# A change to a kernel

A Trainium2 kernel in raw Bass. Each change is traced through the code before it is run; then its result is given, and at the end why.

## The inputs

From the reference program:

~~~python
D_MODEL = 1024
BATCH = 1
SEQ = 512
DEPTH = 1
HEAD_DIM = 64
A_Q_HEADS = 8
A_KV_HEADS = 2
A_WINDOW = 128
B_GROUPS = ((128, 1), (512, 4), (2048, 16))
B_HEADS_PER_GROUP = 8
A_WIDTH = A_Q_HEADS * HEAD_DIM
B_WIDTH = B_HEADS_PER_GROUP * HEAD_DIM
N_BRANCHES = 2
N_BUCKETS = 32
MAX_DISTANCE = 1024
REL_HEADS = A_Q_HEADS + len(B_GROUPS) * B_HEADS_PER_GROUP
PROJ_SIZES = (A_WIDTH, A_KV_HEADS * HEAD_DIM, A_KV_HEADS * HEAD_DIM,
              len(B_GROUPS) * B_WIDTH, len(B_GROUPS) * B_WIDTH, len(B_GROUPS) * B_WIDTH,
              A_WIDTH, B_WIDTH, N_BRANCHES * D_MODEL)
IN_WIDTH = sum(PROJ_SIZES)
EPS = 1e-6
NEG_INF = -1e30
DEPTH_2 = 2
D_MIX = D_MODEL
A_HEADS = 4
A_WIDTH_2 = A_HEADS * HEAD_DIM
A_CHUNK = 128
B_HEADS = 8
B_DK = 64
B_DV = 64
B_WIDTH_2 = B_HEADS * B_DV
B_CONV = 4
B_CHUNK = 64
C_HEADS = 4
C_DK = 32
C_DV = 64
C_KEY = C_HEADS * C_DK
C_WIDTH = C_HEADS * C_DV
C_RANK = 16
C_TAU = 16.0
C_CHUNK = 64
D_FF = 2816
EPS_2 = 1e-5
def setup_inputs(seed=0):
    out = dict(first_inputs(seed))
    for name, value in second_inputs(seed + 1).items():
        if name != "x":
            out[name + "_2"] = value
    return out
def setup_inputs(seed=0):
    import zlib
    import numpy as np
    out = dict(_drawn_inputs(seed))
    spreads = {}
    factors = {'norm_gain': 8.0,
     'q_norm_a': 8.0,
     'k_norm_a': 8.0,
     'q_norm_b': 8.0,
     'k_norm_b': 8.0,
     'sink_a': 8.0,
     'b_merge': 8.0,
     'sgu_ln_g_2': 8.0,
     'sgu_ln_b_2': 58.326,
     'sgu_b_2': 3.52,
     'gdn_norm_g_2': 2.719,
     'gla_gate_up_2': 3.661,
     'gla_gate_b_2': 8.0,
     'gla_norm_g_2': 5.053}
    for name, (base, spread) in spreads.items():
        noise = np.random.default_rng([zlib.crc32(name.encode()), seed]).standard_normal(out[name].shape)
        drawn = base * np.exp(spread * noise) if base else spread * noise
        out[name] = jnp.asarray(drawn.astype(out[name].dtype))
    for name, factor in factors.items():
        out[name] = (out[name] * factor).astype(out[name].dtype)
    return out
~~~

## The kernel

This version passes the check below. Parts that the changes do not touch are left out, as marked.

~~~python
from contextlib import ExitStack
import numpy as np
import concourse.bass as bass
from concourse import mybir
F32 = mybir.dt.float32
F32R = mybir.dt.float32r
ALU = mybir.AluOpType
ACT = mybir.ActivationFunctionType
AXX = mybir.AxisListType.X
P = 128
TOK = 512
D = 1024
KT = D // P
DFF = 2816
FT = DFF // P
LAYERS = 2
# ... lines 17 to 19 left out
CH = 64
NCH = TOK // CH
PAIRS = 4
UP = 2 * FT // 2
DOWN = 2 * KT
INP = 14
OUTP = KT // 2
PER = 2 * UP + 2 * DOWN + INP + OUTP
OFF_UP1, OFF_DN1 = 0, UP
OFF_IN = UP + DOWN
OFF_OUT = OFF_IN + INP
# ... lines 31 to 38 stand in the diff
ORDER = (0, 2, 1, 3)
VW = (128, 256, 256, 256)
PROJ = 22
# ... lines 42 to 66 left out
def slots():
    steps = [(6, 7), (8, 9), (10, 11)] + [(12 + 3 * i, 13 + 3 * i, 14 + 3 * i) for i in range(13)]
    share, last = {}, {0: -5, 1: -5, 2: -4, 3: -3, 4: -2, 5: -1}
# ... lines 70 to 86 left out
def buckets(rel):
    half, exact, far = 16, 8, 1024
# ... lines 89 to 102 left out
def const_columns():
    at, parts = {}, []
# ... lines 105 to 138 left out
PK_LN, PK_CONV, PK_GN, PK_LAN, PK_ALOG, PK_DT, PK_GB, PK_UP = 0, 48, 96, 97, 98, 99, 100, 104
# ... lines 140 to 144 left out
SIGNALS = {
    "mean_matrix_set": "1 / D is written",
    "apart_pe": "nobody waits for these three: such an increment stands between a wait and",
    "apart_dve": "an instruction that is to carry no wait of its own",
# ... lines 149 to 152 left out
    "x_in": "the input",
    "rel_in": "relative position table",
    "first_params_in": "first block's parameters",
    "layer_params_in": "a layer's parameters",
    "spatial_params_in": "a layer's spatial gating parameters",
    "stored": "the output is in DRAM",
# ... lines 159 to 166 stand in the diff
    "ln_shift": "the mean of the first four tiles",
    "ln_shifted": "a tile less that mean",
    "ln_square": "a shifted tile's square",
    "ln_square_sum": "added to the sum of squares",
# ... lines 171 to 184 stand in the diff
    "conv_first": "first tap (ScalarE)",
    "conv_tap": "a further tap (VectorE)",
    "conv_silu": "silu of two tiles",
    "head_square": "squares of a tile",
# ... lines 189 to 280 left out
def program(nc, stream, pk, sg, consts, bias_consts, rel, p1, x_in, out):
    with ExitStack() as ctx:
# ... lines 283 to 286 left out
        def sb(name, kb, shape, dt=F32):
            return nc.alloc_sbuf_tensor_at(name, shape, dt, offset=OFS + int(kb * K1))
        OFS = (nc.sbuf_base + 31) // 32 * 32
        raw = sb("raw", 0, [P, 2, 2048])
        wh = sb("wh", 16, [P, 2, 2048], F32R)
        wl = sb("wl", 32, [P, 2, 2048], F32R)
        x = sb("x", 48, [P, KT, TOK])
        xh = sb("xh", 64, [P, KT, TOK], F32R)
        xl = sb("xl", 80, [P, KT, TOK], F32R)
        hh = sb("hh", 96, [P, FT, TOK], F32R)
        hl = sb("hl", 140, [P, FT, TOK], F32R)
        silu_t = sb("sg_t", 184, [P, 2, TOK])
        hidden = sb("hf", 188, [P, 2, TOK])
        zacc = sb("zacc", 184, [P, TOK])
# ... lines 301 to 307 stand in the diff
        qkv = sb("qkv", 96, [P, 12, TOK])
        qT, kT, vT = qkv[:, 0:4, :], qkv[:, 4:8, :], qkv[:, 8:12, :]
        kN = sb("kN", 120, [P, PAIRS, NCH, CH])
        vN = sb("vN", 128, [P, PAIRS, NCH, CH])
        pT = sb("pT", 136, [P, PAIRS, NCH, CH])
        LT = sb("LT", 144, [P, PAIRS, NCH, CH])
# ... lines 314 to 331 left out
        cqk = sb("cqk", 152, [P, 2, TOK])
        cr = sb("cr", 156, [P, 2, TOK])
        cv = sb("cv", 160, [P, 4, 256])
# ... lines 335 to 337 left out
        pA = sb("pA", 120, [P, 4, 4, CH])
        kdA = sb("kdA", 124, [P, 4, P])
        stA = sb("stA", 126, [P, NCH, CH])
# ... lines 341 to 347 left out
        ps = nc.alloc_psum_tensor("ps", [P, 8, TOK], F32)
# ... lines 349 to 352 left out
        shift_ps, mean_ps, col_ps, rstd_ps = (ps[:, b, :] for b in (4, 5, 6, 7))
# ... lines 354 to 382 left out
        def C(name):
            a, w = CONST_AT[name]
            return const[:, a:a + w]
        sel = C("sel").rearrange("p (a b) -> p a b", a=PAIRS)
        seln = C("seln").rearrange("p (a b) -> p a b", a=2)
        def bc(v, n=NCH):
            return v.unsqueeze(1).to_broadcast([P, n, v.shape[1]])
        def col(v):
            return v.unsqueeze(2).to_broadcast([P, v.shape[1], CH])
        def chunks(v):
            return v.rearrange("p (c t) -> p c t", t=CH)
# ... lines 394 to 406 stand in the diff
        def n_evac(l, p, off):
            n = (min(off, OFF_DN1) + (max(off - OFF_IN, 0) if off <= OFF_DN2 else OFF_DN2 - OFF_IN)) // 2
            if p:
                n += max(min(off, OFF_IN) - OFF_DN1, 0) // 2 + max(off - OFF_DN2, 0) // 2
            return l * (E0_PER + p * 2 * KT) + BASE_E + n
        def c_no(l, off):
            return l * PER + BASE + off
        def eps_col(name):
# ... lines 415 to 428 stand in the diff
                    pe.wait_ge(evac[0], n_evac(l, 0, OFF_IN) + IN_ROWS // 2 + 1)
                    te.matmul(ps[:, 4, :], params[64:80, PK_UP:PK_UP + P], rows[64:80, :], start=True, stop=True).then_inc(s["gla_logits"], 1)
                if j == IN_Z:
                    pe.wait_ge(s["spatial_pool"], l * 3 + 3)
                    for a in range(2):
                        for t in range(4):
                            for b in range(2):
                                h = 2 * a + b
                                mm = te.matmul(ps[64 * b:64 * b + 64, 6 + a, t * P:(t + 1) * P], av[:, t, 64 * h:64 * h + 64],
                                               sgw[:, h, :], start=True, stop=True)
                        mm.then_inc(s["spatial_pe"], 1)
        def in_products_act(l, act, round_chunk):
# ... lines 441 to 443 left out
            for j in range(INP):
                p = j % 2
                n = c_no(l, OFF_IN) + j
                act.wait_ge(s["chunk_used"], n + 1)
                if j in into:
                    dst, fn = into[j]
# ... lines 450 to 453 left out
                    ac.activation(dst[:, :, :], src, fn).then_inc(evac[p], 1)
# ... lines 455 to 572 left out
                dve.sem_inc(s["apart_dve"], 1)
# ... lines 574 to 579 left out
        def norm_squares(act, tiles, n0, first=False, t0=0):
# ... lines 581 to 584 left out
        def norm_roots(act, tiles, n0, scale, eps, first=False, t0=0):
# ... lines 586 to 596 left out
        def heads_norm_pe(pe, n_tiles, n0, first=False):
            for t in range(n_tiles):
# ... lines 599 to 602 left out
                nc.tensor.matmul(ps[:, 6 + t % 2, :], C("head_mean"), tmp[:, t % 2, :], start=True, stop=True).then_inc(s["head_ms"], 1)
# ... lines 604 to 617 left out
            return [qkv[:, t, :] for t in range(8)]
        def o_tiles():
# ... lines 620 to 625 stand in the diff
            for p in range(2):
                pe.wait_ge(evac[p], n_evac(l, p, OFF_IN) + INP // 2)
            pe.wait_ge(s["gla_dve"], l * 16 + 6)
            for c in range(NCH):
# ... lines 630 to 641 left out
            for c in range(NCH):
                b, t = 64 * (c % 2), c // 2
                for h in range(4):
                    mm = te.matmul(ps[32 * h:32 * h + 32, 6 + c % 2, t * CH:(t + 1) * CH], kdA[b:b + 64, t, 32 * h:32 * h + 32],
                                   cv[b:b + 64, t, 64 * h:64 * h + 64], start=True, stop=True)
            mm.then_inc(s["gla_pe"], 1)
            pe.wait_ge(s["gla_dve"], l * 16 + 16)
# ... lines 649 to 657 stand in the diff
            pe.sem_inc(s["apart_pe"], 1)
            for src, b0 in ((kT, 0), (vT, 4)):
                for pr in range(PAIRS):
                    for c in range(NCH):
# ... lines 662 to 806 left out
        def mixer_pool(l, pool):
            gp = nc.gpsimd
# ... lines 809 to 951 left out
        def own(v, r):
# ... lines 953 to 969 left out
        def rest(pool, n, p):
            pool.wait_ge(s["chunk_hi"], n + 1)
            pool.wait_ge(s["chunk_lo"], n)
            nc.gpsimd.tensor_tensor(wl[:, p, :], raw[:, p, :], wh[:, p, :].bitcast(F32), ALU.subtract).then_inc(s["chunk_lo"], 1)
        def block1_pool(pool):
            gp = nc.gpsimd
            pool.dma_start(rel_table[0:32, :], rel).then_inc(s["rel_in"], 16)
            pool.dma_start(params1[:, :], p1).then_inc(s["first_params_in"], 16)
            for k in range(KT):
                pool.wait_ge(s["h_tile_hi"], k + 1)
                gp.tensor_tensor(xl[:, k, :], h_new[:, k % 4, :], xh[:, k, :].bitcast(F32), ALU.subtract).then_inc(s["h_tile_lo"], 1)
# ... lines 981 to 995 left out
            for pr in range(PAIRS):
                pool.wait_ge(s["y_weighted"], 4 * pr + 4)
                gp.tensor_tensor(group_out[:, 1, pr, :], group_out[:, 1, pr, :], group_out[:, 2, pr, :], ALU.add).then_inc(s["y_sum"], 1)
                pool.wait_ge(s["y_sum"], 2 * pr + 1)
                gp.tensor_tensor(group_out[:, 1, pr, :], group_out[:, 1, pr, :], group_out[:, 3, pr, :], ALU.add).then_inc(s["y_sum"], 1)
                for b in range(2):
                    k = 2 * pr + b
                    pool.wait_ge(s["y_hi"], k + 1)
                    gp.tensor_tensor(yl[:, 4 * b + pr, :], group_out[:, b, pr, :], yh[:, 4 * b + pr, :].bitcast(F32), ALU.subtract).then_inc(s["y_lo"], 1)
            for f in range(4):
                pool.wait_ge(s["merge_hi"], f + 1)
# ... lines 1007 to 1013 stand in the diff
            def first_chunk(p):
                act.wait_ge(landed[p], 16)
                ac.activation(wh[:, p, :], raw[:, p, :], ACT.Copy).then_inc(s["chunk_hi"], 1)
# ... lines 1017 to 1024 left out
            ac.activation(bsq[:, 2, :], ps[:, 5, :], ACT.Sqrt, bias=eps_col("eps_l2")).then_inc(s["rms_x"], 1)
            first_chunk(1)
            for k in range(KT):
                act.wait_ge(s["h_tile"], k + 1)
                ac.activation(xh[:, k, :], h_new[:, k % 4, :], ACT.Copy).then_inc(s["h_tile_hi"], 1)
            def copy_out(j):
                c, t = divmod(j, 2)
                kind, a = tile_kind(j)
                act.wait_ge(s["chunk_used"] if t else s["tile_done"], c + 1)
                src = ps[:, j % 2, :]
                if kind == "v":
                    w, col = VW[ORDER[a // 4]], v_col(a)
                    ac.activation(vg[:, 2 * t:2 * t + 2, col:col + w], src[:, 0:2 * w].rearrange("p (a b) -> p a b", a=2), ACT.Copy).then_inc(s["tile_copied"], 1)
                elif kind == "z":
                    if a == 6:
                        act.wait_ge(s["qk_normed"], len(QK))
                    ac.activation(gate_tile(a), src, ACT.Copy).then_inc(s["tile_copied"], 1)
# ... lines 1042 to 1125 left out
        def block1_dve(dve, rest_chunk):
# ... lines 1127 to 1147 left out
            def normed(m):
                kind, a = tile_kind(QK[m])
                first = a < 4
                dve.wait_ge(s["qk_rstd"], 2 * m + 2)
                dve.wait_ge(s["tile_copied"], QK[m] + 1)
                dst = qg[:, q_slot(a), :] if kind == "q" else kg[:, k_slot(a), :]
                if kind == "q":
                    f = cols[:, 3:4] if first else cols[:, 4:5]
                else:
                    f = params1[:, P1_QN + 1:P1_QN + 2] if first else params1[:, P1_QN + 3:P1_QN + 4]
                ve.scalar_tensor_tensor(out=dst, in0=dst, scalar=f, in1=bsq[:, 2 + m % 2, :], op0=ALU.mult, op1=ALU.mult).then_inc(s["qk_normed"], 1)
# ... lines 1159 to 1256 left out
        def block1_pe(pe):
# ... lines 1258 to 1286 left out
                            mm.then_inc(s["chunk_used"] if t else s["tile_done"], 1)
# ... lines 1288 to 1291 left out
            def h_tiles():
                for j in range(2, TILES):
# ... lines 1294 to 1301 left out
                    if kind == "v":
                        w, r = VW[ORDER[a // 4]], VIEW[ORDER[a // 4]]
                        for tt in (2 * t, 2 * t + 1):
                            dst = ps[:, j % 2, w * (tt % 2):w * (tt % 2) + w]
# ... lines 1306 to 1310 left out
                                        mm.then_inc(s["chunk_used"] if t else s["tile_done"], 1)
# ... lines 1312 to 1318 left out
                                    mm.then_inc(s["chunk_used"] if t else s["tile_done"], 1)
# ... lines 1320 to 1414 left out
            for f in range(4):
# ... lines 1416 to 1426 left out
                for b in range(2):
                    for t in range(2):
                        dst = ps[:, (2 * p if b == 0 else 4 + 2 * (f % 2)) + t, :]
                        mm = features(n + 2, 4, lambda k: yh[:, 4 * b + k, :], lambda k: yl[:, 4 * b + k, :], dst, 1024 * b + t * P, P, 256)
                mm.then_inc(s["chunk_used"], 1)
                n += 3
            for j in range(4):
# ... lines 1434 to 1445 left out
                mm.then_inc(s["chunk_used"], 1)
                n += 1
        @block.sync
        def _(sp):
            sp.dma_start(x[:, :, :], x_in).then_inc(s["x_in"], 16)
            sp.dma_start(raw[:, 0, :], stream[0]).then_inc(landed[0], 16)
            sp.dma_start(const[:, :], consts).then_inc(s["consts_in"], 16)
            sp.dma_start(raw[:, 1, :], stream[1]).then_inc(landed[1], 16)
            sp.dma_start(bias_cst[:, :], bias_consts).then_inc(s["bias_consts_in"], 16)
            with sp.Fori(1, N_CHUNKS // 2) as i:
                for p in range(2):
                    sp.wait_ge(s["chunk_lo"], i * 2 + p - 1)
# ... lines 1458 to 1464 stand in the diff
        def _(pool):
            gp = nc.gpsimd
            def hidden_rest(l, w, i):
                n = l * 22 + w * 11 + i + 1
                pool.wait_ge(s["hidden_hi"], n)
                gp.tensor_tensor(hl[:, bass.ds(i * 2, 2), :], hidden[:, :, :], hh[:, bass.ds(i * 2, 2), :].bitcast(F32), ALU.subtract).then_inc(s["hidden_lo"], 1)
            def down_rests(l, off):
                with pool.Fori(0, KT - 1) as f:
# ... lines 1473 to 1507 stand in the diff
            ac = nc.scalar
            def round_chunk(n, p):
                act.wait_ge(landed[p], (n - p) * 8 + 16)
                act.wait_ge(s["chunk_used"], n - 1)
                ac.activation(wh[:, p, :], raw[:, p, :], ACT.Copy).then_inc(s["chunk_hi"], 1)
            def up(l, w, i, off):
                n = c_no(l, off) + i * 2
                act.wait_ge(s["chunk_used"], n + 1)
                act.wait_ge(evac[1], n_evac(l, 1, off) + i)
                ac.activation(silu_t[:, :, :], ps[:, 0:2, :], ACT.Silu).then_inc(evac[0], 1)
                round_chunk(n + 2, 0)
                act.wait_ge(evac[1], n_evac(l, 1, off) + i + 1)
                ac.activation(hh[:, bass.ds(i * 2, 2), :], hidden[:, :, :], ACT.Copy).then_inc(s["hidden_hi"], 1)
                round_chunk(n + 3, 1)
            def squares(l, w, tiles, evicted=None):
                for k in tiles:
                    n = (l * 3 + w) * 6
                    act.wait_ge(s["ln_shifted"], (l * 3 + w) * 8 + k + 1)
                    if k >= 4:
                        evicted(k)
                    if k >= 3:
                        act.wait_ge(s["ln_square_sum"], n + k - 2)
# ... lines 1530 to 1564 stand in the diff
                    act.wait_ge(evac[1], n_evac(l, 1, off) + k + 1)
                with act.Fori(0, 5) as f:
                    for p in range(2):
                        round_chunk(c_no(l, off) + f * 2 + p + 2, p)
                n = c_no(l, off) + 2
                squares(l, w, (0, 1, 2, 3))
                for f in (5, 6):
                    squares(l, w, (f - 1,), evicted)
                    round_chunk(n + 2 * f, 0)
                    round_chunk(n + 2 * f + 1, 1)
# ... lines 1575 to 1582 stand in the diff
                act.wait_ge(s["layer_params_in"], l * 16 + 16)
                with act.Fori(0, UP // 2) as i:
                    up(l, 0, i, OFF_UP1)
                down(l, 0, OFF_DN1)
                in_products_act(l, act, round_chunk)
                mixer_act(l, act)
                def evicted(k):
                    if k < 6:
                        act.wait_ge(evac[0], n_evac(l, 0, OFF_OUT) + 2)
                    elif k == 6:
                        act.wait_ge(s["out_early_x"], l + 1)
                    else:
                        act.wait_ge(evac[1], n_evac(l, 1, OFF_OUT) + 2)
                n = c_no(l, OFF_OUT) + 2
                round_chunk(n, 0)
                round_chunk(n + 1, 1)
                squares(l, 1, (0, 1, 2, 3))
# ... lines 1600 to 1607 stand in the diff
        @block.vector
        def _(dve):
            ve = nc.vector
            def rest_chunk(n, p):
                dve.wait_ge(s["chunk_hi"], n + 1)
                ve.tensor_tensor(wl[:, p, :], raw[:, p, :], wh[:, p, :].bitcast(F32), ALU.subtract).then_inc(s["chunk_lo"], 1)
            def up(l, w, i, off):
                n = c_no(l, off) + i * 2
                rest_chunk(n + 2, 0)
                dve.wait_ge(s["chunk_used"], n + 2)
                dve.wait_ge(evac[0], n_evac(l, 0, off) + i + 1)
                dve.wait_ge(s["hidden_lo"], l * 22 + w * 11 + i + 1)
                ve.tensor_tensor(hidden[:, :, :], ps[:, 2:4, :], silu_t[:, :, :], ALU.mult).then_inc(evac[1], 1)
                rest_chunk(n + 3, 1)
            def add_sum(l, w, k, m):
                dve.wait_ge(s["z_sum"], l * 27 + w * 9 + m)
                ve.tensor_tensor(zacc[:, :], zacc[:, :], x[:, k, :], ALU.add).then_inc(s["z_sum"], 1)
            def shift(l, w):
                n = l * 3 + w
                dve.wait_ge(s["ln_shift"], n + 1)
                for k in range(KT):
                    ve.scalar_tensor_tensor(out=x[:, k, :], in0=shift_ps, scalar=-2.0, in1=x[:, k, :], op0=ALU.mult, op1=ALU.add).then_inc(s["ln_shifted"], 1)
                dve.wait_ge(s["z_sum"], l * 27 + w * 9 + 5)
                ve.scalar_tensor_tensor(out=zacc[:, :], in0=shift_ps, scalar=-8.0, in1=zacc[:, :], op0=ALU.mult, op1=ALU.add).then_inc(s["z_sum"], 1)
            def add_squares(l, w, tiles):
                n = l * 3 + w
                for k in tiles:
# ... lines 1635 to 1637 left out
                    ve.tensor_tensor(sqacc[:, :], sqacc[:, :], sqt[:, k % 2, :], ALU.add).then_inc(s["ln_square_sum"], 1)
            def down(l, w, off):
                with dve.Fori(0, 2) as i:
                    for q in range(2):
                        f = i * 2 + q
                        dve.wait_ge(s["chunk_used"], c_no(l, off) + i * 4 + q * 2 + 2)
                        xf = x[:, bass.ds(f, 1), :].rearrange("p a t -> p (a t)")
                        ve.scalar_tensor_tensor(out=xf, in0=ps[:, 2 * q, :], scalar=0.5 / ALPHA, in1=xf, op0=ALU.mult, op1=ALU.add).then_inc(evac[1], 1)
                        dve.wait_ge(evac[1], n_evac(l, 1, off) + f + 1)
                        dve.wait_ge(s["z_sum"], l * 27 + w * 9 + f + 1)
                        ve.tensor_tensor(zacc[:, :], zacc[:, :], xf, ALU.add).then_inc(s["z_sum"], 1)
                shift(l, w)
                for f in range(4, KT):
                    dve.wait_ge(s["chunk_used"], c_no(l, off) + f * 2 + 2)
                    dve.wait_ge(s["ln_shifted"], (l * 3 + w) * 8 + f + 1)
                    ve.scalar_tensor_tensor(out=x[:, f, :], in0=ps[:, f % 2 * 2, :], scalar=0.5 / ALPHA, in1=x[:, f, :], op0=ALU.mult, op1=ALU.add).then_inc(evac[1], 1)
                    if f < 7:
                        dve.wait_ge(evac[1], n_evac(l, 1, off) + f + 1)
# ... lines 1656 to 1667 stand in the diff
                ve.tensor_tensor(lncol[:, 1, :], lncol[:, 0, :], lncol[:, 0, :], ALU.mult).then_inc(s["ln_column"], 1)
                dve.wait_ge(s["ln_column"], n * 4 + 2)
# ... lines 1670 to 1708 stand in the diff
            dve.memset(cols[:, 2:3], EPS_L2).then_inc(s["columns_set"], 1)
            dve.memset(exp_a[:, :], 0.0).then_inc(s["columns_set"], 1)
            dve.wait_ge(s["columns_set"], 4)
            dve.sem_inc(s["level_t"], 8)
            block1_dve(dve, rest_chunk)
            with dve.Fori(0, LAYERS) as l:
                dve.wait_ge(s["chunk_lo"], c_no(l, OFF_UP1) + 2)
                dve.sem_inc(s["apart_dve"], 1)
                with dve.Fori(0, UP // 2) as i:
                    up(l, 0, i, OFF_UP1)
# ... lines 1719 to 1725 stand in the diff
                ve.memset(zacc[:, :], 0.0).then_inc(s["z_sum"], 1)
                def add_products(j):
                    p = j % 2
                    dve.wait_ge(s["chunk_used"], c_no(l, OFF_OUT) + j + 1)
                    if j == 2:
                        dve.wait_ge(s["ln_shifted"], l * 24 + 8 + 6)
                    ve.scalar_tensor_tensor(out=x[:, 2 * j:2 * j + 2, :], in0=ps[:, 2 * p:2 * p + 2, :], scalar=1.0 / ALPHA, in1=x[:, 2 * j:2 * j + 2, :], op0=ALU.mult, op1=ALU.add).then_inc(evac[p], 1)
# ... lines 1733 to 1738 stand in the diff
                add_products(2)
                add_squares(l, 1, (1, 2, 3))
                for k, ready in ((6, (s["out_early"], l + 1)), (7, (s["chunk_used"], c_no(l, OFF_OUT) + OUTP))):
                    dve.wait_ge(*ready)
                    dve.wait_ge(s["ln_shifted"], l * 24 + 8 + k + 1)
                    ve.scalar_tensor_tensor(out=x[:, k, :], in0=ps[:, k - 4, :], scalar=1.0 / ALPHA, in1=x[:, k, :], op0=ALU.mult, op1=ALU.add).then_inc(
                        evac[1] if k == 7 else s["out_early_x"], 1)
                    if k == 6:
                        dve.wait_ge(s["out_early_x"], l + 1)
# ... lines 1748 to 1754 stand in the diff
                    up(l, 1, i, OFF_UP2)
# ... lines 1756 to 1762 stand in the diff
            def accumulate(dst, ks, wslice, rh, rl, start, stop):
                steps = []
                for k in ks:
                    steps += [(wh, rh, k), (wh, rl, k), (wl, rh, k)]
                for m, (w, r, k) in enumerate(steps):
                    mm = te.matmul(dst, wslice(w, k), r(k), start=(start and m == 0), stop=(stop and m == len(steps) - 1))
                return mm
            def chunk_t(l, off, i, p, cols=256, order=range(KT), ready=None):
                n = c_no(l, off) + i
                pe.wait_ge(s["chunk_lo"], n + 1)
                if ready:
                    for m, k in enumerate(order):
                        ready(k)
                        for j in range(cols // P):
                            cs = slice(k * cols + j * P, k * cols + (j + 1) * P)
                            for a, (w, r) in enumerate(((wh, xh), (wh, xl), (wl, xh))):
                                mm = te.matmul(ps[:, 2 * p + j, :], w[:, p, cs], r[:, k, :], start=(m == 0 and a == 0), stop=(m == KT - 1 and a == 2))
                    mm.then_inc(s["chunk_used"], 1)
                    return
                for j in range(cols // P):
                    mm = accumulate(ps[:, 2 * p + j, :], range(KT),
                                    lambda w, k: w[:, p, k * cols + j * P:k * cols + (j + 1) * P],
                                    lambda k: xh[:, k, :], lambda k: xl[:, k, :], True, True)
                mm.then_inc(s["chunk_used"], 1)
            def chunk_n(l, off, i, p):
                n = c_no(l, off) + i
                pe.wait_ge(s["chunk_lo"], n + 1)
                for t in range(4):
                    steps = [(xx, w, k) for k in range(KT) for xx, w in ((xh, wh), (xl, wh), (xh, wl))]
                    dst = ps[:, 2 * p + t // 2, 256 * (t % 2):256 * (t % 2) + 256]
                    for m, (a, w, k) in enumerate(steps):
# ... lines 1794 to 1805 stand in the diff
                mm = accumulate(ps[:, 2 * q, :], range(11), lambda w_, k: w_[:, p, k * P:(k + 1) * P],
                                lambda k: hh[:, 11 * p + k, :], lambda k: hl[:, 11 * p + k, :], p == 0, p == 1)
                mm.then_inc(s["chunk_used"], 1)
            def down(l, w, off):
                with pe.Fori(0, 2) as i:
                    for q in range(2):
                        pe.wait_ge(evac[1], n_evac(l, 1, off) + i * 2 + q - 1)
# ... lines 1813 to 1816 left out
                for f in range(4, KT):
                    pe.wait_ge(evac[1], n_evac(l, 1, off) + f - 1)
# ... lines 1819 to 1824 left out
                pe.wait_ge(evac[1], n_evac(l, 1, off) + KT)
            def shift(l, w):
                pe.wait_ge(s["z_sum"], l * 27 + w * 9 + 5)
                te.matmul(shift_ps, C("feat_mean"), zacc[:, :], start=True, stop=True).then_inc(s["ln_shift"], 1)
            def by_token(m, v, first, last):
                for t in range(4):
                    mm = te.matmul(col_ps[:, 4 * m + t:4 * m + t + 1], v[:, t * P:(t + 1) * P], C("feat_mean")[:, 0:1], start=first and m == 0 and t == 0, stop=last and m == 1 and t == 3)
# ... lines 1832 to 1854 stand in the diff
                pe.wait_ge(evac[0], n_evac(l, 0, OFF_DN1))
# ... lines 1856 to 1862 stand in the diff
                    pe.wait_ge(evac[j % 2], n_evac(l, j % 2, OFF_OUT) + j // 2)
                    chunk_t(l, OFF_OUT, j, j % 2, order=order,
                            ready=None if j else lambda k: pe.wait_ge(s["mixed_lo"], l * 8 + order.index(k) + 1))
# ... lines 1866 to 1869 left out
                for j in (2, 3):
                    pe.wait_ge(evac[j % 2], n_evac(l, j % 2, OFF_OUT) + j // 2)
                    pe.wait_ge(s["chunk_lo"], c_no(l, OFF_OUT) + j + 1)
                    mm = out_tile(j, 0, range(KT))
                    if j == 2:
                        shift(l, 1)
                        out_tile(j, 1, range(KT)).then_inc(s["chunk_used"], 1)
                    else:
                        mm.then_inc(s["out_early"], 1)
                        out_tile(j, 1, range(5))
                        sums(l, 1)
# ... lines 1881 to 1887 stand in the diff
                pe.wait_ge(evac[0], n_evac(l, 0, OFF_DN2))
                pe.sem_inc(s["apart_pe"], 1)
                down(l, 2, OFF_DN2)
                norm(l, 2)
# ... lines 1892 to 1959 left out
def lay_out(a):
    parts = first_chunks(a)
# ... lines 1962 to 1986 left out
~~~

## The check

Each version is built for the chip and then run in the instruction-level simulator with its race detector on. The run must end, and the outputs must be finite and agree with the reference within bounds. A version can fail by a data race, a semaphore race, a deadlock, NaN or inf, wrong values, a read of memory that it has not written, or a refusal by the build. The simulator fills memory that was never written with NaN and refuses most reads of bytes that still belong to an earlier tile.

## Change 1, to the kernel above

~~~diff
--- before.py
+++ after.py
@@ -31,8 +31,6 @@
 OFF_UP2 = OFF_OUT + OUTP
 OFF_DN2 = OFF_UP2 + UP
 K1 = 1024
-EARLY, LATE = (0, 1, 2, 3, 4, 6), (5, 7)
-X_ORDER = (0, 1, 2, 3, 5, 4, 7, 6)
 VIEW = (1, 1, 4, 4)
 HALF = (128, 64, 64, 64)
 WIDE = (True, True, False, False)
@@ -159,8 +157,7 @@
     "chunk_hi": "ScalarE has rounded a chunk to its hi part",
     "chunk_lo": "a chunk's lo part is written",
     "chunk_used": "TensorE is through with a chunk",
-    "x_parts_early": "a tile of x's parts, of those VectorE subtracts",
-    "x_parts_late": "and of those GpSimd subtracts",
+    "x_parts": "a tile of x's parts are written",
     "hidden_hi": "two hidden tiles' hi parts",
     "hidden_lo": "and their lo parts",
     "z_sum": "the running sum of z over tiles",
@@ -171,14 +168,12 @@
     "out_early": "the last but one tile of the mixer's product is in PSUM",
     "out_early_x": "and added to x",
     "ln_mean": "mean of the shifted tiles, over all partitions",
-    "ln_mean_sb": "and in SBUF",
+    "half_hi": "ScalarE has rounded the first half of the chunk after a norm",
     "ln_columns": "mean and mean square by token",
     "ln_column": "VectorE's steps on these columns",
     "ln_std": "root by token",
-    "ln_diagonal": "1 / std on the diagonal",
     "ln_rstd": "1 / std over all partitions",
-    "ln_centred": "a tile centred by VectorE",
-    "ln_centred_pool": "and by GpSimd",
+    "ln_centred": "a centred tile",
     "ln_scaled": "a tile times gain / std",
     "ln_x": "ScalarE has written a tile of x",
     "ln_hi": "its hi part",
@@ -301,7 +296,6 @@
         zn = sb("zn", 96, [P, KT, TOK])
         sqacc = sb("sqa", 186, [P, TOK])
         sqt = sb("sqt", 188, [P, 2, TOK])
-        diag = sb("diag", 192, [P, 4, P])
         lncol = sb("lncol", 194, [P, 4, 4])
         const = sb("cst", 196, [P, NC])
         params = sb("pkt", 196 + NC * 4 / K1 + 0.03125, [P, NPK])
@@ -394,13 +388,7 @@
         landed = [sem("landed0"), sem("landed1")]
         evac = [sem("evac0"), sem("evac1")]
         s = {name: sem(name) for name in SIGNALS}
-        xr = [s["x_parts_early"], s["x_parts_late"]]
         block = ctx.enter_context(nc.Block())
-        def parts(k):
-            return xr[k in LATE]
-        def parts_at(l, w, k):
-            own = LATE if k in LATE else EARLY
-            return (l * 3 + w) * len(own) + own.index(k) + 1
         BASE_E = (BASE - MERGE0) // 2
         E0_PER = (OFF_DN1 + OFF_DN2 - OFF_IN) // 2
         N_CHUNKS = BASE + LAYERS * PER + 2
@@ -415,14 +403,14 @@
             k = ("eps_ln", "eps2", "eps_l2").index(name)
             return cols[:, k:k + 1]
         IN_ROWS, IN_CQK, IN_CV, IN_AU, IN_AV, IN_CR, IN_Z = range(6, 13)
-        def in_products_pe(l, pe, chunk_t, chunk_n, ready):
+        def in_products_pe(l, pe, chunk_t, chunk_n):
             te = nc.tensor
-            for j in range(INP):
+            for j in range(2, INP):
                 pe.wait_ge(evac[j % 2], n_evac(l, j % 2, OFF_IN) + j // 2)
                 if j in (IN_CV, IN_AV):
                     chunk_n(l, OFF_IN, j, j % 2)
                 else:
-                    chunk_t(l, OFF_IN, j, j % 2, 128 if j == IN_ROWS else 256, ready=None if j else ready)
+                    chunk_t(l, OFF_IN, j, j % 2, 128 if j == IN_ROWS else 256)
                 if 2 <= j < 6:
                     heads_norm_pe(pe, 2, l * 14 + 2 * (j - 2), first=(j == 2))
                 if j == IN_CQK:
@@ -620,6 +608,8 @@
             return [oT[:, pr, :] for pr in range(PAIRS)]
         def oA_tiles():
             return [oA[:, a, :] for a in range(2)]
+        def gla_at(c, h):
+            return ps[64 * (h % 2):64 * (h % 2) + 64, 2 * (h // 2) + c % 2, c // 2 * CH:(c // 2 + 1) * CH]
         def mixer_pe(l, pe):
             te = nc.tensor
             hn = l * 14
@@ -649,9 +639,11 @@
             for c in range(NCH):
                 b, t = 64 * (c % 2), c // 2
                 for h in range(4):
-                    dst = ps[64 * (h % 2):64 * (h % 2) + 64, 2 * (h // 2) + c % 2, t * CH:(t + 1) * CH]
-                    te.matmul(dst, stA[32 * h:32 * h + 32, c, :], cqk[32 * h:32 * h + 32, 0, c * CH:(c + 1) * CH], start=True, stop=False)
-                    mm = te.matmul(dst, cv[b:b + 64, t, 64 * h:64 * h + 64], pA[b:b + 64, h, t, :], start=False, stop=True)
+                    te.matmul(gla_at(c, h), stA[32 * h:32 * h + 32, c, :], cqk[32 * h:32 * h + 32, 0, c * CH:(c + 1) * CH], start=(t == 0), stop=False)
+            for c in range(NCH):
+                b, t = 64 * (c % 2), c // 2
+                for h in range(4):
+                    mm = te.matmul(gla_at(c, h), cv[b:b + 64, t, 64 * h:64 * h + 64], pA[b:b + 64, h, t, :], start=False, stop=(t == 3))
             mm.then_inc(s["gla_pe"], 1)
             heads_norm_pe(pe, 2, hn + 8)
             pe.wait_ge(s["head_std"], l * 14 + 10)
@@ -1007,7 +999,7 @@
                 gp.tensor_tensor(merge_l[:, 2 * f:2 * f + 2, :], merge[:, 2, :, :], merge_h[:, 2 * f:2 * f + 2, :].bitcast(F32), ALU.subtract).then_inc(s["merge_lo"], 1)
             for k in range(KT):
                 pool.wait_ge(s["x1_hi"], k + 1)
-                gp.tensor_tensor(xl[:, k, :], x[:, k, :], xh[:, k, :].bitcast(F32), ALU.subtract).then_inc(parts(k), 1)
+                gp.tensor_tensor(xl[:, k, :], x[:, k, :], xh[:, k, :].bitcast(F32), ALU.subtract).then_inc(s["x_parts"], 1)
         X_SLOT = (0, 1, 3, 5)
         def block1_act(act, round_chunk):
             ac = nc.scalar
@@ -1458,7 +1450,7 @@
                     sp.dma_start(raw[:, p, :], stream[bass.ds(i * 2 + p, 1)].rearrange("a p n -> (a p) n")).then_inc(landed[p], 16)
             for m in range(4):
                 k = 2 * m
-                sp.wait_ge(s["ln_x"], 24 * LAYERS - KT + max(X_ORDER.index(k), X_ORDER.index(k + 1)) + 1)
+                sp.wait_ge(s["ln_x"], 24 * LAYERS - KT + 2 * m + 2)
                 sp.dma_start(out[:, k:k + 2, :], x[:, k:k + 2, :]).then_inc(s["stored"], 16)
             sp.wait_ge(s["stored"], 4 * 16)
         @block.gpsimd
@@ -1473,35 +1465,20 @@
                     for p in range(2):
                         rest(pool, c_no(l, off) + f * 2 + p + 2, p)
                 rest(pool, c_no(l, off) + DOWN, 0)
-            def norm_pool(l, w, last):
-                n = l * 3 + w
-                pool.wait_ge(s["ln_mean_sb"], n + 1)
-                for k in range(2, 6):
-                    gp.tensor_tensor(x[:, k, :], x[:, k, :], sqt[:, 0, :], ALU.subtract).then_inc(s["ln_centred_pool"], 1)
-                rest(pool, last, 1)
-                for k in LATE:
-                    pool.wait_ge(s["ln_hi"], n * 8 + k + 1)
-                    pool.wait_ge(s["ln_x"], n * 8 + X_ORDER.index(k) + 1)
-                    gp.tensor_tensor(xl[:, k, :], x[:, k, :], xh[:, k, :].bitcast(F32), ALU.subtract).then_inc(parts(k), 1)
             block1_pool(pool)
             pool.sem_inc(s["hidden_lo"], 1)
             with pool.Fori(0, LAYERS) as l:
-                for k in (EARLY[-1], LATE[-1]):
-                    pool.wait_ge(parts(k), parts_at(l, 0, k))
+                pool.wait_ge(s["x_parts"], l * 24 + 8)
                 pool.dma_start(params[:, :], pk[bass.ds(l, 1)].rearrange("a p n -> (a p) n")).then_inc(s["layer_params_in"], 16)
                 with pool.Fori(0, UP // 2) as i:
                     hidden_rest(l, 0, i)
                 down_rests(l, OFF_DN1)
-                norm_pool(l, 0, c_no(l, OFF_DN1) + DOWN + 1)
+                pool.wait_ge(s["ln_x"], l * 24 + 8)
                 pool.dma_start(sgp[:, :], sg[bass.ds(l, 1)].rearrange("a p n -> (a p) n")).then_inc(s["spatial_params_in"], 16)
                 mixer_pool(l, pool)
-                for j in range(OUTP - 1):
-                    rest(pool, c_no(l, OFF_OUT) + j + 2, j % 2)
-                norm_pool(l, 1, c_no(l, OFF_OUT) + OUTP + 1)
                 with pool.Fori(0, UP // 2) as i:
                     hidden_rest(l, 1, i)
                 down_rests(l, OFF_DN2)
-                norm_pool(l, 2, c_no(l, OFF_DN2) + DOWN + 1)
                 pool.wait_ge(s["ln_x"], l * 24 + 24)
         @block.scalar
         def _(act):
@@ -1530,35 +1507,24 @@
                     ac.activation(sqt[:, k % 2, :] if k else sqacc[:, :], x[:, k, :], ACT.Square).then_inc(s["ln_square"], 1)
             def root_table(l):
                 ac.activation(exp_root[:, :], cols[:, 0:1], ACT.Sqrt)
-            def norm(l, w, last):
+            def half(n, h):
+                act.wait_ge(landed[1], (n - 1) * 8 + 16)
+                act.wait_ge(s["chunk_used"], n - 1)
+                c = slice(1024 * h, 1024 * h + 1024)
+                ac.activation(wh[:, 1, c], raw[:, 1, c], ACT.Copy).then_inc(*((s["chunk_hi"], 1) if h else (s["half_hi"], 1)))
+            def norm(l, w):
                 n = l * 3 + w
-                act.wait_ge(s["ln_mean"], n + 1)
-                ac.activation(sqt[:, 0, :], mean_ps, ACT.Copy).then_inc(s["ln_mean_sb"], 1)
                 act.wait_ge(s["ln_column"], n * 4 + 3)
                 ac.activation(lncol[:, 2, :], lncol[:, 1, :], ACT.Sqrt, bias=eps_col("eps_ln")).then_inc(s["ln_std"], 1)
-                round_chunk(last, 1)
                 c = PK_LN + 16 * w + 8
-                def part(k):
+                def whole(k):
+                    ac.activation(x[:, k, :], zn[:, k, :], ACT.Identity, bias=params[:, c + k:c + k + 1]).then_inc(s["ln_x"], 1)
+                for k in range(KT):
                     act.wait_ge(s["ln_scaled"], n * 8 + k + 1)
                     ac.activation(xh[:, k, :], zn[:, k, :], ACT.Identity, bias=params[:, c + k:c + k + 1]).then_inc(s["ln_hi"], 1)
-                def whole(k):
-                    ac.activation(x[:, k, :], zn[:, k, :], ACT.Identity, bias=params[:, c + k:c + k + 1]).then_inc(s["ln_x"], 1)
-                part(0)
-                part(1)
-                whole(0)
-                part(2)
-                whole(1)
-                part(3)
-                whole(2)
-                part(4)
-                whole(3)
-                part(5)
-                whole(5)
-                part(6)
-                whole(4)
-                part(7)
-                whole(7)
-                whole(6)
+                    if k:
+                        whole(k - 1)
+                whole(KT - 1)
                 act.wait_ge(s["ln_x"], n * 8 + 8)
             def down(l, w, off):
                 def evicted(k):
@@ -1575,8 +1541,10 @@
                 squares(l, w, (6,), evicted)
                 round_chunk(n + 14, 0)
                 root_table(l)
+                half(n + 15, 0)
                 squares(l, w, (7,), evicted)
-                norm(l, w, n + 15)
+                half(n + 15, 1)
+                norm(l, w)
             act.wait_ge(s["consts_in"], 16)
             block1_act(act, round_chunk)
             with act.Fori(0, LAYERS) as l:
@@ -1600,8 +1568,10 @@
                 round_chunk(n + 2, 0)
                 squares(l, 1, (4, 5, 6), evicted)
                 root_table(l)
+                half(n + 3, 0)
                 squares(l, 1, (7,), evicted)
-                norm(l, 1, n + 3)
+                half(n + 3, 1)
+                norm(l, 1)
                 with act.Fori(0, UP // 2) as i:
                     up(l, 1, i, OFF_UP2)
                 down(l, 2, OFF_DN2)
@@ -1656,12 +1626,27 @@
                         add_sum(l, w, f, f + 2)
                         add_squares(l, w, ((1, 2, 3, 4), (5,), (6,))[f - 4])
                 dve.wait_ge(evac[1], n_evac(l, 1, off) + KT)
-            def norm(l, w):
+            def rest_half(n, h):
+                c = slice(1024 * h, 1024 * h + 1024)
+                if h:
+                    dve.wait_ge(s["chunk_hi"], n + 1)
+                ve.tensor_tensor(wl[:, 1, c], raw[:, 1, c], wh[:, 1, c].bitcast(F32), ALU.subtract).then_inc(*((s["chunk_lo"], 1) if h else (s["apart_dve"], 1)))
+            def norm(l, w, last):
                 n = l * 3 + w
                 def centre(k):
-                    ve.tensor_tensor(x[:, k, :], x[:, k, :], sqt[:, 0, :], ALU.subtract).then_inc(s["ln_centred"], 1)
-                dve.wait_ge(s["ln_mean_sb"], n + 1)
-                centre(0)
+                    ve.tensor_tensor(x[:, k, :], x[:, k, :], mean_ps, ALU.subtract).then_inc(s["ln_centred"], 1)
+                def scaled(k):
+                    dve.wait_ge(s["ln_centred"], n * 8 + k + 1)
+                    c = PK_LN + 16 * w + k
+                    ve.scalar_tensor_tensor(out=zn[:, k, :], in0=x[:, k, :], scalar=params[:, c:c + 1], in1=rstd_ps, op0=ALU.mult, op1=ALU.mult).then_inc(s["ln_scaled"], 1)
+                def low(k):
+                    dve.wait_ge(s["ln_hi"], n * 8 + k + 1)
+                    dve.wait_ge(s["ln_scaled"], n * 8 + k + 1)
+                    c = PK_LN + 16 * w + 8 + k
+                    ve.scalar_tensor_tensor(out=xl[:, k, :], in0=zn[:, k, :], scalar=params[:, c:c + 1], in1=xh[:, k, :].bitcast(F32),
+                                            op0=ALU.add, op1=ALU.subtract).then_inc(s["x_parts"], 1)
+                dve.wait_ge(s["half_hi"], n + 1)
+                rest_half(last, 0)
                 dve.wait_ge(s["ln_columns"], n + 1)
                 ve.tensor_copy(lncol[:, 0, :], col_ps[:, 0:4]).then_inc(s["ln_column"], 1)
                 dve.wait_ge(s["ln_column"], n * 4 + 1)
@@ -1670,39 +1655,17 @@
                 ve.tensor_tensor(lncol[:, 1, :], col_ps[:, 4:8], lncol[:, 1, :], ALU.subtract).then_inc(s["ln_column"], 1)
                 dve.wait_ge(s["ln_std"], n + 1)
                 ve.reciprocal(lncol[:, 3, :], lncol[:, 2, :]).then_inc(s["ln_column"], 1)
-                dve.wait_ge(s["ln_column"], n * 4 + 4)
-                ve.scalar_tensor_tensor(out=diag[:, :, :], in0=C("ident").unsqueeze(1).to_broadcast([P, 4, P]), scalar=float(D),
-                                        in1=lncol[:, 3, :].unsqueeze(2).to_broadcast([P, 4, P]), op0=ALU.mult, op1=ALU.mult).then_inc(s["ln_diagonal"], 1)
-                for k in (1, 6, 7):
-                    centre(k)
-                def scaled(k):
-                    if 2 <= k < 6:
-                        dve.wait_ge(s["ln_centred_pool"], n * 4 + k - 1)
-                    else:
-                        dve.wait_ge(s["ln_centred"], n * 4 + (0, 1, 6, 7).index(k) + 1)
-                    c = PK_LN + 16 * w + k
-                    ve.scalar_tensor_tensor(out=zn[:, k, :], in0=x[:, k, :], scalar=params[:, c:c + 1], in1=rstd_ps, op0=ALU.mult, op1=ALU.mult).then_inc(s["ln_scaled"], 1)
-                def low(k):
-                    dve.wait_ge(s["ln_hi"], n * 8 + k + 1)
-                    dve.wait_ge(s["ln_scaled"], n * 8 + k + 1)
-                    c = PK_LN + 16 * w + 8 + k
-                    ve.scalar_tensor_tensor(out=xl[:, k, :], in0=zn[:, k, :], scalar=params[:, c:c + 1], in1=xh[:, k, :].bitcast(F32),
-                                            op0=ALU.add, op1=ALU.subtract).then_inc(parts(k), 1)
+                dve.wait_ge(s["chunk_lo"], last)
+                rest_half(last, 1)
+                dve.wait_ge(s["ln_mean"], n + 1)
+                centre(0)
                 dve.wait_ge(s["ln_rstd"], n + 1)
                 scaled(0)
-                scaled(1)
-                low(0)
-                scaled(2)
-                low(1)
-                scaled(3)
-                low(2)
-                scaled(4)
-                low(3)
-                scaled(5)
-                low(4)
-                scaled(6)
-                scaled(7)
-                low(6)
+                for k in range(1, KT):
+                    centre(k)
+                    scaled(k)
+                    low(k - 1)
+                low(KT - 1)
             dve.memset(mean_matrix[:, :], 1.0 / D).then_inc(s["mean_matrix_set"], 1)
             dve.memset(cols[:, 0:1], EPS2 / ALPHA ** 2).then_inc(s["columns_set"], 1)
             dve.memset(cols[:, 1:2], EPS2).then_inc(s["columns_set"], 1)
@@ -1719,7 +1682,7 @@
                 dve.wait_ge(evac[1], n_evac(l, 1, OFF_DN1))
                 ve.memset(zacc[:, :], 0.0).then_inc(s["z_sum"], 1)
                 down(l, 0, OFF_DN1)
-                norm(l, 0)
+                norm(l, 0, c_no(l, OFF_DN1) + DOWN + 1)
                 in_products_dve(l, dve, rest_chunk)
                 mixer_dve(l, dve)
                 dve.wait_ge(s["delta_done"], l * 4 + 4)
@@ -1733,6 +1696,9 @@
                     dve.wait_ge(evac[p], n_evac(l, p, OFF_OUT) + j // 2 + 1)
                     for k in range(2):
                         add_sum(l, 1, 2 * j + k, 2 * j + k + (1 if j < 2 else 2))
+                    if j == 0:
+                        dve.wait_ge(s["chunk_lo"], c_no(l, OFF_OUT) + 2)
+                    rest_chunk(c_no(l, OFF_OUT) + j + 2, p)
                 add_products(0)
                 add_products(1)
                 shift(l, 1)
@@ -1748,7 +1714,7 @@
                         add_sum(l, 1, 6, 8)
                         add_squares(l, 1, (4, 5, 6))
                 dve.wait_ge(evac[1], n_evac(l, 1, OFF_OUT) + 2)
-                norm(l, 1)
+                norm(l, 1, c_no(l, OFF_OUT) + OUTP + 1)
                 dve.wait_ge(s["chunk_lo"], c_no(l, OFF_UP2) + 2)
                 dve.sem_inc(s["apart_dve"], 1)
                 with dve.Fori(0, UP // 2) as i:
@@ -1756,7 +1722,7 @@
                 dve.wait_ge(evac[1], n_evac(l, 1, OFF_DN2))
                 ve.memset(zacc[:, :], 0.0).then_inc(s["z_sum"], 1)
                 down(l, 2, OFF_DN2)
-                norm(l, 2)
+                norm(l, 2, c_no(l, OFF_DN2) + DOWN + 1)
         @block.tensor
         def _(pe):
             te = nc.tensor
@@ -1794,12 +1760,12 @@
                         mm = te.matmul(dst, a[:, k, t * P:(t + 1) * P], w[:, p, k * 256:(k + 1) * 256],
                                        start=(m == 0), stop=(m == len(steps) - 1))
                 mm.then_inc(s["chunk_used"], 1)
-            def up(l, w, i, off, ready=None):
+            def up(l, w, i, off):
                 for p in range(2):
                     pe.wait_ge(evac[p], n_evac(l, p, off) + i)
-                    chunk_t(l, off, i * 2 + p, p, ready=None if p else ready)
+                    chunk_t(l, off, i * 2 + p, p)
             def normed(l, w):
-                return lambda k: pe.wait_ge(parts(k), parts_at(l, w, k))
+                return lambda k: pe.wait_ge(s["x_parts"], l * 24 + w * 8 + k + 1)
             def down_half(l, w, f, q, p, off):
                 n = c_no(l, off) + f * 2 + p
                 pe.wait_ge(s["chunk_lo"], n + 1)
@@ -1832,23 +1798,45 @@
                 return mm
             def sums(l, w):
                 pe.wait_ge(s["z_sum"], l * 27 + w * 9 + 9)
-                te.matmul(mean_ps, C("feat_mean"), zacc[:, :], start=True, stop=False)
                 by_token(0, zacc, True, False)
                 pe.wait_ge(s["ln_square_sum"], (l * 3 + w) * 6 + 6)
                 by_token(1, sqacc, False, False)
             def norm(l, w):
                 n = l * 3 + w
-                te.matmul(mean_ps, C("feat_mean"), x[:, 7, :], start=False, stop=True).then_inc(s["ln_mean"], 1)
                 by_token(0, x[:, 7, :], False, False)
                 pe.wait_ge(s["ln_square"], n * 8 + 8)
                 by_token(1, sqt[:, 1, :], False, True).then_inc(s["ln_columns"], 1)
-                pe.wait_ge(s["ln_diagonal"], n + 1)
-                te.matmul(rstd_ps, C("feat_mean"), diag[:, :, :].rearrange("p a t -> p (a t)"), start=True, stop=True).then_inc(s["ln_rstd"], 1)
+                for m, dst, name, ready in ((0, mean_ps, "ln_mean", 1), (3, rstd_ps, "ln_rstd", 4)):
+                    pe.wait_ge(s["ln_column"], n * 4 + ready)
+                    for t in range(4):
+                        mm = te.matmul(dst[:, t * P:(t + 1) * P], lncol[:, m, t:t + 1].to_broadcast([P, P]), C("ident"), start=True, stop=True)
+                    mm.then_inc(s[name], 1)
+            def first_two(l, off, ready):
+                n = c_no(l, off)
+                for p in range(2):
+                    pe.wait_ge(evac[p], n_evac(l, p, off))
+                pe.wait_ge(s["chunk_lo"], n + 1)
+                def products(p, k):
+                    for j in range(2):
+                        c = 256 * k + P * j
+                        for a, (w, r) in enumerate(((wh, xh), (wh, xl), (wl, xh))):
+                            mm = te.matmul(ps[:, 2 * p + j, :], w[:, p, c:c + P], r[:, k, :], start=(k == 0 and a == 0), stop=(k == KT - 1 and a == 2))
+                    if k == KT - 1:
+                        mm.then_inc(s["chunk_used"], 1)
+                for k in range(KT):
+                    ready(k)
+                    products(0, k)
+                    if k == 0:
+                        pe.wait_ge(s["chunk_lo"], n + 2)
+                    if k < 4:
+                        products(1, k)
+                for k in range(4, KT):
+                    products(1, k)
             pe.sem_inc(s["level_x"], 4)
             pe.sem_inc(s["level_tx"], 4)
             block1_pe(pe)
             with pe.Fori(0, LAYERS) as l:
-                up(l, 0, 0, OFF_UP1, normed(l, 0))
+                first_two(l, OFF_UP1, normed(l, 0))
                 with pe.Fori(1, UP // 2) as i:
                     up(l, 0, i, OFF_UP1)
                 pe.wait_ge(s["hidden_lo"], l * 22 + 7)
@@ -1856,7 +1844,8 @@
                 pe.sem_inc(s["apart_pe"], 1)
                 down(l, 0, OFF_DN1)
                 norm(l, 0)
-                in_products_pe(l, pe, chunk_t, chunk_n, normed(l, 1))
+                first_two(l, OFF_IN, normed(l, 1))
+                in_products_pe(l, pe, chunk_t, chunk_n)
                 mixer_pe(l, pe)
                 order = (0, 1, 6, 7, 2, 3, 4, 5)
                 for j in range(2):
@@ -1881,7 +1870,7 @@
                         out_tile(j, 1, range(5, KT)).then_inc(s["chunk_used"], 1)
                 pe.wait_ge(evac[1], n_evac(l, 1, OFF_OUT) + 2)
                 norm(l, 1)
-                up(l, 1, 0, OFF_UP2, normed(l, 2))
+                first_two(l, OFF_UP2, normed(l, 2))
                 with pe.Fori(1, UP // 2) as i:
                     up(l, 1, i, OFF_UP2)
                 pe.wait_ge(s["hidden_lo"], l * 22 + 11 + 7)
~~~

### Trace

1. The hunks, in order:
- Constants: `EARLY`, `LATE` and `X_ORDER` go.
- SIGNALS: one `x_parts` replaces two counters; `half_hi` appears; `ln_mean_sb`, `ln_diagonal` and `ln_centred_pool` go.
- SBUF: `diag` (192 to 194 KiB) goes.
- `in_products_pe`: starts at j=2.
- `mixer_pe`: the GLA output (banks 0 to 3) is made in two passes.
- Pool: block 1 counts `x_parts`; `norm_pool` and the rests of the out chunks go.
- Sync: the expression of the `ln_x` thresholds changes.
- ScalarE: `half` rounds the chunk after a norm in two pieces; `norm` runs in plain tile order.
- VectorE: `rest_half`; `norm` does all centring from bank 5; `add_products` gains `rest_chunk`.
- TensorE: `norm` broadcasts `lncol` into banks 5 and 7; `first_two` interleaves two chunks.

2. GLA, `start=(t == 0)`. Does a later chunk's product lose its state term? Chunk c goes to bank 2*(h//2)+c%2, columns 64*(c//2), partitions 64*(h%2). Only c=0 (banks 0, 2) and c=1 (banks 1, 3) start, once per bank and pair of quadrants. The Trainium skill's PSUM page says `first_mm` clears bits over the whole bank on the quadrants written, and a matmul without it overwrites where the bit is clear. So c=2..7 overwrite at fresh columns, and the second loop, `start=False`, adds. The values are right.

3. `x_parts` counts. Block 1 on Pool gives 8, then each norm gives 8. `normed(l, w)` waits l*24+w*8+k+1. For l=0, w=0 that is 1..8, from block 1; w=1 is 9..16, from norm 0; l=1, w=0 is 25..32, from norm 2 of layer 0. Pool's `l * 24 + 8` is 8, then 32. The counts agree. Sync's `24 * LAYERS - KT + 2 * m + 2` fits the new order, where `whole(k)` is the (k+1)th increment.

4. TensorE `norm`. The mean is `lncol[:, 0, t:t+1].to_broadcast([P, P])` as stationary against `ident`: out[i, j] = lncol[j, 0, t], the token mean on every partition. Likewise slot 3 gives 1 / std, so the old factor D and `feat_mean` drop out together. The waits are n*4+1 (after the copy) and n*4+4 (after the reciprocal), and VectorE makes four increments per norm. Does the reciprocal depend on the mean? Not on its product in bank 5: `centre(0)`, which reads that, comes after it. Bank 5 is read by VectorE while TensorE writes bank 7, so no bank is shared. Each `centre` has one PSUM input, which is legal.

5. `half` for the down norms. With c the first down chunk, `last` = c+17. `half(n + 15, 0)` with n=c+2 is chunk c+17, waiting for `chunk_used` c+16, so all down chunks have been used. VectorE waits `half_hi` after its last tile is added; ScalarE's `squares(7)` waits only for that addition. VectorE then waits `chunk_lo` at `last`, which Pool reaches with `rest(pool, c_no(l, off) + DOWN, 0)`. No cycle here. Sync reloads `raw[:, 1, :]` only at `chunk_lo` last+1, after both halves.

6. `first_two`. It waits `chunk_lo` n+1, and n+2 after the first tile. VectorE's `rest_half(last, 1)` precedes all the `low` steps, so n+2 does not depend on this product. The four accumulations lie in four banks; `chunk_used` goes to n+1 after `products(0, 7)` and n+2 after `products(1, 7)`. This ordering serves ScalarE's silu, which reads banks 0 and 1.

7. `add_products` on VectorE, with c = `c_no(l, OFF_OUT)`. The added line is `rest_chunk(c_no(l, OFF_OUT) + j + 2, p)`, inside the function and without a condition on j. It begins with `dve.wait_ge(s["chunk_hi"], n + 1)`, which for j = 0, 1, 2 is `chunk_hi` at c+3, c+4, c+5. Pool used to do these rests and could stand waiting without holding VectorE.

ScalarE in this part runs `round_chunk(n, 0)`, `round_chunk(n + 1, 1)`, `squares(l, 1, (0, 1, 2, 3))`, `round_chunk(n + 2, 0)`, with n=c+2. After the first two, `chunk_hi` is c+4; c+5 comes only from the third, behind the squares.

j=0: VectorE waits `chunk_used` c+1, adds, and waits `chunk_lo` c+2 and `chunk_hi` c+3. ScalarE's rounding of c+2 needs `chunk_used` c+1, so it goes on.
j=1: `chunk_hi` c+4 needs `chunk_used` c+2, which TensorE gives. It goes on.

Then `shift(l, 1)` runs on VectorE: TensorE's shift product in the j=2 branch waits for `z_sum` 5, which the first four tiles supply, and for `chunk_lo` c+3, which j=0 supplied. All eight `ln_shifted` increments appear.

j=2: VectorE waits `chunk_hi` c+5. Can ScalarE get there? `squares` at k=3 has `act.wait_ge(s["ln_square_sum"], n + k - 2)`, with its own n = (l*3+1)*6. For l=0 that is 7. Norm 0 left six increments, from tiles 1 to 6. The seventh is tile 1 of this norm, from `add_squares(l, 1, (1, 2, 3))`.

8. Is there an earlier `add_squares` in this part? The VectorE order is contiguous through the diff and the following lines: `add_products(0)`, `add_products(1)`, `shift(l, 1)`, `add_products(2)`, `add_squares(l, 1, (1, 2, 3))`. Tile 1 is therefore added only after `add_products(2)` returns from its rest. Lines 1635 to 1637 are left out, but they lie within `add_squares`, before its increment, and cannot move that call.

The cycle is: VectorE, in the rest of chunk c+4, waits `chunk_hi` c+5; ScalarE raises it only after `squares` k=3; that waits `ln_square_sum` 7; VectorE raises it only after the rest. Both engines issue in order. Could `half` have raised `chunk_hi` beyond one per chunk? Its first half increments `half_hi`, its second `chunk_hi`, so the count stays one per chunk.

9. TensorE cannot break the cycle: its j=2 product is finished, and at j=3 it waits for evictions and sums. Pool has gone on to `hidden_rest`, which waits `hidden_hi`. Apart from `first_chunk`, which runs only in block 1, no other printed line raises either counter.

10. Remaining access: `rest_half(last, 0)` signals only `apart_dve`, while TensorE learns of it through the second half's `chunk_lo`. The skill describes VectorE's queue as strict FIFO, and a wait on VectorE's own `ln_column` lies between the halves. No failure is shown there.

11. Weighing: the arithmetic and most counts hold, but step 7's cycle is met in layer 0's mixer output on every schedule, before any later output. The forecast is that VectorE and ScalarE will wait on each other for ever.

Verdict before the run: it deadlocks (chance of passing: 3 in 100).

### Result

The version deadlocked.

~~~text
DeadlockException: Deadlock detected!
simulate(): machine quiescent with 23 timeline(s) still parked — deadlock:
  Core 0: DVE waits for ACT, ACT waits for DVE.
  The program has branches, so an instruction said to be still to come may never run.
  Core 0: DVE is stuck at I-4989 (TensorTensor, kernel.py:1583): chunk_hi (Sem117) is 98 and must be >= 99. ACT I-1655 (Activation, kernel.py:1489) adds 1 on each pass of its loop, and ACT is stuck in that loop at I-2379; 37 more instructions would add to it.
  Core 0: ACT is stuck at I-2379 (Activation, kernel.py:1507): ln_square_sum (Sem127) is 6 and must be >= 7. DVE I-3998 (TensorTensor, kernel.py:1608) adds 1 on each pass of its loop, and DVE is stuck in that loop at I-4989; 17 more instructions would add to it.
  Core 0: SP is stuck at I-13451 (FusedRegOps
~~~

## Trying a fix

Steps 7 and 8 found it. VectorE's `chunk_hi`, 98 short of 99, is c+4 short of c+5 in `rest_chunk` at j = 2; ScalarE's `ln_square_sum`, 6 short of 7, awaits tile 1's square. That rest must follow `add_squares(l, 1, (1, 2, 3))`. The message is cut at SP.

~~~diff
--- before.py
+++ after.py
@@ -1699,5 +1699,6 @@
                     if j == 0:
                         dve.wait_ge(s["chunk_lo"], c_no(l, OFF_OUT) + 2)
-                    rest_chunk(c_no(l, OFF_OUT) + j + 2, p)
+                    if j < 2:
+                        rest_chunk(c_no(l, OFF_OUT) + j + 2, p)
                 add_products(0)
                 add_products(1)
@@ -1705,4 +1706,5 @@
                 add_products(2)
                 add_squares(l, 1, (1, 2, 3))
+                rest_chunk(c_no(l, OFF_OUT) + 4, 0)
                 for k, ready in ((6, (s["out_early"], l + 1)), (7, (s["chunk_used"], c_no(l, OFF_OUT) + OUTP))):
                     dve.wait_ge(*ready)
~~~

Tile 1's addition now frees ScalarE's `squares` at k = 3, and tile 3 then passes too. Rounding chunk c+4 needs only `chunk_used` c+3, which VectorE has already seen. `chunk_lo` still reaches c+5 before `norm` waits for it, and TensorE's j = 3 needs only c+4. No buffer or count is new. The remaining risk is a fault in the later code that the deadlock hid, above all the unrun up and down phases after this norm. Chance of passing: 85 in 100.

The patched version passed the check.

The run confirms that the moved rest cures the deadlock and that nothing behind it fails, though the patched version was not run on a chip. Only the early place of chunk c+4's rest is given up. "That rest must follow" is too strict: rounding c+4 before square 3 on ScalarE should also serve (not run). "needs only `chunk_used` c+3": it also needs `landed[0]`, which `chunk_lo` c+3 allows.

## Why change 1 failed

The rule comes from the code, and the runs bear it out: two in-order engines deadlock when each waits for an increment that stands behind the other's wait and nothing else raises either counter. One such wait alone is harmless, if the other engine's wait can be met. Before the change Pool did this rest and could stand waiting, so VectorE went on to `add_squares(l, 1, (1, 2, 3))`.

A chip would hang too: the Trainium skill's debugging page lists an unsatisfiable set of semaphore waits as a cause of hangs, and no other increment would come.

The trace in hindsight. Steps 7 and 8 decided it, and the values in the message settle that layer 0 is meant.

Step 9 is false in a detail: at j=3 TensorE "waits for evictions and sums". The wait on `evac[1]` at j=3 has the value `add_products(1)` itself waited for, and so is met. What is unmet in the printed lines is `sums`, which needs `z_sum` 9 of this norm when `add_products(2)` has brought it to 8.

Step 5 is false in a detail too: `squares` of tile 7 does not wait "only for that addition". It also waits for `ln_shifted` of tile 7 and for `ln_square_sum` of tile 5. VectorE issues both before its last addition, so the step's conclusion stands.

Step 8 touched left-out lines but rested only on the printed call order. The deadlocked run did not test the outputs behind steps 2 and 4. The patched version keeps the lines of steps 2, 4 and 10 and passed, which agrees with all three.

To carry over. When work moves from an engine that could stand waiting to one that also feeds the producer, list the moved wait's producer and check that nothing queued ahead of its increment needs a later instruction of the new engine.
